# A change to a kernel

A Trainium2 kernel in raw Bass. Each change is traced through the code before it is run; then its result is given, and at the end why.

## The inputs

From the reference program:

~~~python
D_MODEL = 1024
BATCH = 1
SEQ = 512
DEPTH = 1
SB_HEADS = 8
SB_HEAD_DIM = 64
SB_WIDTH = SB_HEADS * SB_HEAD_DIM
Q_BLOCK = 128
CONV_WIDTH = D_MODEL // 2
CONV_K = 3
MEM_LEN = 256
MEM_HEADS = 4
MEM_HEAD_DIM = D_MODEL // MEM_HEADS
FFN_HIDDEN = -(-8 * D_MODEL // (3 * 256)) * 256
EPS = 1e-6
IN_SPLITS = (SB_WIDTH, SB_WIDTH, SB_WIDTH, CONV_WIDTH, CONV_WIDTH, CONV_WIDTH, D_MODEL, D_MODEL)
IN_WIDTH = sum(IN_SPLITS)
GRID_W = 64
CTX_LEN = 256
N_MIXERS = 2
N_MOD = 6
NORM_EPS = 1e-6
NA_HEADS = 16
NA_HEAD_DIM = D_MODEL // NA_HEADS
NA_WIN_H = 8
NA_WIN_W = 16
HY_FILTER_WIDTH = 64
HY_EMB_DIM = 33
HY_BANDS = (HY_EMB_DIM - 1) // 2
HY_SHORT_WIDTH = 3
HY_DECAY_TARGET = 1e-2
HY_SHORT_DECAY_PCT = 0.3
HY_LONG_DECAY_PCT = 1.5
D_FF = 2816
FFN_CONV_WIDTH = 3
_drawn_inputs = setup_inputs
def setup_inputs(seed=0):
    out = dict(first_inputs(seed))
    for name, value in second_inputs(seed + 1).items():
        if name != "x":
            out[name + "_2"] = value
    return out
def setup_inputs(seed=0):
    import zlib
    import numpy as np
    out = dict(_drawn_inputs(seed))
    spreads = {}
    factors = {'norm_mem_q': 8.0,
     'norm_mem_kv': 7.546,
     'l0_norm1_2': 8.0,
     'l0_na_q_gain_2': 8.0,
     'l0_na_k_gain_2': 8.0,
     'l0_na_rpb_2': 8.0,
     'l0_ffn_conv_b_2': 29.532,
     'l0_norm2_2': 7.713}
    for name, (base, spread) in spreads.items():
        noise = np.random.default_rng([zlib.crc32(name.encode()), seed]).standard_normal(out[name].shape)
        drawn = base * np.exp(spread * noise) if base else spread * noise
        out[name] = __import__('jax').numpy.asarray(drawn.astype(out[name].dtype))
    for name, factor in factors.items():
        out[name] = (out[name] * factor).astype(out[name].dtype)
    return out
~~~

## The kernel

This version passes the check below. Parts that the changes do not touch are left out, as marked.

~~~python
from contextlib import ExitStack
import numpy as np
import concourse.bass as bass
from concourse import mybir
F32 = mybir.dt.float32
F32R = mybir.dt.float32r
ACT = mybir.ActivationFunctionType
ALU = mybir.AluOpType
AX = mybir.AxisListType
P = 128
SEQ, MEM, CTX, D = 512, 256, 256, 1024
KT = D // P
TT = SEQ // P
SB_HEADS, SB_DIM = 8, 64
MEM_HEADS, MEM_DIM = 4, 256
# ... lines 16 to 20 left out
EPS = 1e-6
# ... lines 22 to 28 stand in the diff
          ("nup0", FH, 2048), ("ndown0", KT, FH * P), ("nup1", FH, 2048), ("ndown1", KT, FH * P)]
INPUTS = ["x", "mem", "norm_mix", "w_in", "conv_w", "w_branch_a", "w_branch_b", "w_mix_out", "norm_mem_q",
# ... lines 31 to 35 left out
    table, at = {}, 0
    for n, (name, units, size) in enumerate(LAYERS):
        after = LAYERS[n + 1][2] if n + 1 < len(LAYERS) else 0
# ... lines 39 to 52 left out
def first_apart(eng, n, base, body, split_done):
    if not split_done:
        over(eng, n, base, body)
# ... lines 56 to 67 stand in the diff
    c = np.zeros((P, C_ALL), np.float32)
# ... lines 69 to 84 left out
def program(nc, t, consts, out):
    tab = layer_table()
    n_units = sum(x[1] for x in tab.values())
    ctx = ExitStack()
    with ctx:
        base = 16512
        def place(name, off, shape, dt=F32):
            return nc.alloc_sbuf_tensor_at(name, shape, dt, offset=base + 4 * off)
        xT = place("xT", 0, [P, KT, SEQ])
        raw = [place(f"w_raw{s}", 4096 + 2048 * s, [P, 2048]) for s in range(2)]
        whi = [place(f"w_hi{s}", 8192 + 2048 * s, [P, 2048], F32R) for s in range(2)]
        wlo = [place(f"w_lo{s}", 12288 + 2048 * s, [P, 2048], F32R) for s in range(2)]
        h_hi = place("h_hi", 16384, [P, KT, SEQ], F32R)
        h_lo = place("h_lo", 20480, [P, KT, SEQ], F32R)
# ... lines 99 to 103 left out
        G = 26368
        ident = cst[:, C_IDENT:C_IDENT + P]
        one = cst[:, C_ONE:C_ONE + 1]
        eps = cst[:, C_EPS:C_EPS + 1]
# ... lines 108 to 110 left out
        sumsq = small[:, 8:16]
        std0 = small[:, 16:24]
        rstd0 = small[:, 24:32]
# ... lines 114 to 116 left out
        V_MIX, V_MQ, V_MKV, V_FFN, V_FIN, V_N1, V_N2, V_CONV, V_C, V_CC, V_QG, V_KG, V_CB = \
# ... lines 118 to 121 left out
        vcol = lambda n: vecA[:, n:n + 1]
        tb = [place("tb0", G + 9728, [P, 512]), place("tb1", G + 24064, [P, 512])]
        tb3 = [tb[0], place("tb3", G + 11776, [P, 512])]
        sq = place("sq", G + 10240, [P, 2, SEQ])
        sqacc = place("sqacc", G + 11264, [P, SEQ])
        xn = place("x_rows", G + 16384, [P, TT, D])
        rowsA = place("rowsA", G + 20480, [P, P])
        rowsB = place("rowsB", G + 20608, [P, P])
        junk = place("junk", 16384, [P, D])
        qk_hi = place("qk_hi", G + 0, [P, 8, SEQ], F32R)
        qk_lo = place("qk_lo", G + 4096, [P, 8, SEQ], F32R)
        v_hi = place("v_hi", G + 8192, [P, TT, 512], F32R)
# ... lines 134 to 156 stand in the diff
        vm_hi = place("vm_hi", G + 16384, [P, 2, D], F32R)
        vm_lo = place("vm_lo", G + 18432, [P, 2, D], F32R)
# ... lines 159 to 170 left out
        MOD_GROUPS = [(0, 1024, True), (1024, 1024, True), (2048, 2048, False), (4096, 2048, False)]
# ... lines 172 to 203 left out
        bias = [place(f"bias{b}", G + 22016 + 768 * b, [P, 3, 8, 32]) for b in range(2)]
# ... lines 205 to 216 left out
        ps = ctx.enter_context(nc.psum_tensor("ps", [P, 8, 512], F32))
        def bank(n, cols=512):
            return ps[:, n, 0:cols]
        def sem(name):
            return ctx.enter_context(nc.semaphore(name))
        w_dma = [sem(f"w_dma{s}") for s in range(2)]
        w_hi, w_lo, pe_done, evac = sem("w_hi"), sem("w_lo"), sem("pe_done"), sem("evac")
        cst_in, vec_in = sem("cst_in"), sem("vec_in")
        x_in = [sem(f"x_in{n}") for n in range(TT)]
        mc_in = [sem(f"mc_in{n}") for n in range(4)]
        cstr_done, vec_T, vec_sb = sem("cstr_done"), sem("vec_T"), sem("vec_sb")
        ss_x, std_x, rstd_x = sem("ss_x"), sem("std_x"), sem("rstd_x")
        xT_ps, xT_dve, xT_act = sem("xT_ps"), sem("xT_dve"), sem("xT_act")
        stat_ps, std_done, rstd_done, r_ps = sem("stat_ps"), sem("std_done"), sem("rstd_done"), sem("r_ps")
        ht, hhi, hlo = sem("ht"), sem("hhi"), sem("hlo")
        x_sq, x_acc = sem("x_sq"), sem("x_acc")
        split_hi = sem("split_hi")
# ... lines 234 to 240 stand in the diff
            "tri_ps", "wt_done", "wt_hi", "wt_lo", "pv_ps", "o_hi_done", "o_lo_done"))
        mc_ss, mc_std, mc_rstd, mc_scaled, mc_T, mc_hi, mc_lo = (sem(n) for n in (
            "mc_ss", "mc_std", "mc_rstd", "mc_scaled", "mc_T", "mc_hi", "mc_lo"))
        sig_done = sem("sig_done")
        br_step, mg_done, mg_hi = sem("br_step"), sem("mg_done"), sem("mg_hi")
# ... lines 246 to 259 left out
        bias_done = sem("bias_done")
        nv_ps, nv_hi, nv_lo = sem("nv_ps"), sem("nv_hi"), sem("nv_lo")
        ns_ps, ns_red, ns_max, ns_exp, ns_rden, ns_norm = (sem(n) for n in (
            "ns_ps", "ns_red", "ns_max", "ns_exp", "ns_rden", "ns_norm"))
        np_ps, np_h, np_l, no_ps, no_hi, no_lo = (sem(n) for n in ("np_ps", "np_h", "np_l", "no_ps", "no_hi", "no_lo"))
# ... lines 265 to 270 stand in the diff
            if 1 <= i <= 4:
                return [dict(j=i - 1, raw=k_raw, hi=k_hi, lo=k_lo, tmp=None, raw_c=kc_raw, hi_c=kc_hi, lo_c=kc_lo,
                             unit=i - 1, round=3 * (i - 1))]
            if 5 <= i <= 8:
                return [dict(j=i - 5, raw=q_raw, hi=q_hi, lo=q_lo, tmp=hsq, raw_c=None, hi_c=None, lo_c=None,
                             unit=i - 1, round=12 + 2 * (i - 5))]
# ... lines 277 to 312 left out
        def _(sp):
# ... lines 314 to 323 left out
            def pair_layer(name, w, col0=0, after_first=None):
                b, n, _, _ = tab[name]
                def body(i, s, last):
                    dst = raw[s][:, :].rearrange("p (k n) -> p k n", n=256)
                    load(b + i, s, [(dst[:, 4 * g:4 * g + 4, :], w[:, 4 * g:4 * g + 4, at(i * 256 + col0, 256)])
                                    for g in range(2)])
                    if after_first and i == 0:
                        after_first()
                over(sp, n, b, body)
            def two_layer(name, w, col_a, col_b):
                b, n, _, _ = tab[name]
                def body(i, s, last):
                    dst = raw[s][:, :].rearrange("p (k n) -> p k n", n=256)
                    load(b + i, s, [(dst[:, :, 128 * g:128 * g + 128], w[:, :, at(i * 128 + c, 128)])
                                    for g, c in enumerate((col_a, col_b))])
                over(sp, n, b, body)
            def down_layer(name, w, k0):
                b, n, _, _ = tab[name]
                def body(i, s, last):
                    dst = raw[s][:, 0:FH * P].rearrange("p (k n) -> p k n", n=P)
                    load(b + i, s, [(dst[:, lo:hi, :], w[:, k0 + lo:k0 + hi, at(i * 128, 128)])
# ... lines 345 to 355 stand in the diff
                s = (b + i) % 2
# ... lines 357 to 419 left out
        def _(act):
            act.dma_start(cst[:, :], consts).then_inc(cst_in, 16)
            def split_w(u, s, size):
                act.wait_ge(w_dma[s], 16 * u + (32 if s == 0 else 16))
                if not isinstance(u, int) or u >= 2:
                    act.wait_ge(pe_done, u - 1)
                act.activation(whi[s][:, 0:size], raw[s][:, 0:size], ACT.Copy).then_inc(w_hi, 1)
            def next_split(name, i, s, last):
                b, _, size, after = tab[name]
                if not last or after:
                    split_w(b + i + 1, 1 - s, after if last else size)
# ... lines 431 to 443 left out
            for n in range(TT):
# ... lines 445 to 447 left out
                act.activation(junk[:, :], xn[:, n, :], ACT.Square, accum_out=sumsq[:, n:n + 1]).then_inc(ss_x, 1)
            act.wait_ge(ss_x, TT)
            act.activation(std0[:, 0:4], sumsq[:, 0:4], ACT.Sqrt, bias=eps, scale=1.0 / D).then_inc(std_x, 1)
            for k in range(1, KT, 2):
                act.wait_ge(xT_ps, KT * (TT - 1) + k + 1)
# ... lines 453 to 458 stand in the diff
                next_split("qk", i, s, i == n - 1)
                act.wait_ge(pe_done, b + i + 1)
# ... lines 461 to 543 stand in the diff
                    act.wait_ge(evac, b + i + 1)
# ... lines 545 to 552 stand in the diff
                if i == 1:
# ... lines 554 to 557 left out
                if i < 4:
                    act.wait_ge(pe_done, b + i + 1)
# ... lines 560 to 567 stand in the diff
                next_split("mem_q", i, s, i == n - 1)
                act.wait_ge(pe_done, b + i + 1)
                for m in range(2):
                    act.activation(qm_hi[:, 2 * i + m, :], bank(2 * s + m), ACT.Copy,
                                   scale=MEM_DIM ** -0.5).then_inc(split_hi, 1)
# ... lines 573 to 578 left out
            def mem_exp(g):
                act.wait_ge(ms_max, g + 1)
                for n in range(TT):
                    act.activation(em[:, g % 2, n, :], ps[:, 2 * (g % 2) + n // 2, 256 * (n % 2):256 * (n % 2) + 256],
                                   ACT.Exp, bias=nmax[:, 4 * (g % 2) + n:4 * (g % 2) + n + 1],
                                   accum_out=den[:, 4 * (g % 2) + n:4 * (g % 2) + n + 1]).then_inc(ms_exp, 1)
            mem_exp(0)
            for g in range(MEM_HEADS):
# ... lines 587 to 589 left out
                    mem_out(g - 1)
# ... lines 591 to 596 stand in the diff
            def up(name, count):
                b, n, _, _ = tab[name]
                def body(i, s, last, split=True):
                    if split:
                        next_split(name, i, s, last)
                    act.wait_ge(pe_done, b + i + 1)
                    act.activation(sg[:, at(s), :], ps[:, 2 * s:2 * s + 1, :], ACT.Silu).then_inc(silu_done, 1)
                    act.wait_ge(af_done, count + i + 1)
                    act.activation(a_hi[:, at(i), :], af[:, at(s), :], ACT.Copy).then_inc(a_hi_done, 1)
                first_apart(act, n, b, body, not count)
            up("up0", 0)
# ... lines 608 to 613 stand in the diff
            act.activation(hc_hi[:, :, :], ctxT[:, :, :], ACT.Copy).then_inc(hc_h, 1)
            next_split("na_qkv", 0, tab["na_qkv"][0] % 2, False)
# ... lines 616 to 686 left out
            with act.Fori(1, 7, 2) as a:
                na_pair(a, 1)
# ... lines 689 to 694 stand in the diff
            high_parts_shifted(4, 24, tb)
            def up_conv(name, count):
                b, n, _, _ = tab[name]
                def body(i, s, last, split=True):
                    if split:
                        next_split(name, i, s, last)
                    act.wait_ge(pe_done, b + i + 1)
                    act.activation(gs[:, at(s), 1:1 + SEQ], ps[:, 2 * s + 1:2 * s + 2, :], ACT.Copy).then_inc(gs_done, 1)
                    act.wait_ge(gc_step, 3 * i + (3 * count + 3))
                    act.activation(gl[:, at(s), :], gc[:, at(s), :], ACT.Gelu, bias=vecA[:, at(i + (V_CB + count))]).then_inc(gl_done, 1)
                    act.wait_ge(gf_done, i + (count + 1))
                    act.activation(a_hi[:, at(i), :], gf[:, at(s), :], ACT.Copy).then_inc(ga_hi, 1)
# ... lines 707 to 714 left out
        def _(dve):
            v = nc.vector
            def split_w(u, s, size):
                dve.wait_ge(w_hi, u + 1)
                v.tensor_tensor(wlo[s][:, 0:size], raw[s][:, 0:size], whi[s][:, 0:size].bitcast(F32),
                                ALU.subtract).then_inc(w_lo, 1)
            def next_split(name, i, s, last):
                b, _, size, after = tab[name]
                if not last or after:
                    split_w(b + i + 1, 1 - s, after if last else size)
            def low(out, full, high):
                return v.tensor_tensor(out, full, high.bitcast(F32), ALU.subtract)
# ... lines 727 to 752 left out
            v.tensor_copy(vecB[:, 0:NB_ROWS], bank(1)[:, 0:NB_ROWS]).then_inc(vec_sb, 1)
# ... lines 754 to 762 stand in the diff
                next_split("qk", i, s, i == n - 1)
                for m in range(2):
                    j = 2 * i + m
                    dve.wait_ge(split_hi, j + 1)
# ... lines 767 to 778 stand in the diff
                s = (b + i) % 2
                next_split("conv_in", i, s, i == n - 1)
# ... lines 781 to 793 left out
            for i in range(n):
# ... lines 795 to 797 left out
                if i:
                    dve.wait_ge(evac, b + i)
# ... lines 800 to 802 left out
                for m in range(2):
# ... lines 804 to 862 stand in the diff
                s = (b + i) % 2
                next_split("branch", i, s, i == n - 1)
                dve.wait_ge(pe_done, b + i + 1)
# ... lines 866 to 872 left out
                for m in range(2):
                    j = 2 * i + m
                    dve.wait_ge(br_step, j + 1)
                    v.tensor_tensor(mg[:, m, :], mg[:, m, :], mt[:, m, :], ALU.add).then_inc(mg_done, 1)
                for m in range(2):
                    j = 2 * i + m
# ... lines 879 to 885 stand in the diff
                    dve.wait_ge(pe_done, b + i + 1)
                    for m in range(per):
                        x = xT[:, at(i * per + m), :]
# ... lines 889 to 893 left out
                    r.then_inc(evac, 1)
                    for m in range(0 if norm is None else per):
# ... lines 896 to 905 stand in the diff
# ... lines 906 to 912 left out
                if i < 4:
# ... lines 914 to 917 left out
                    last.then_inc(evac, 1)
                else:
# ... lines 920 to 926 stand in the diff
# ... lines 927 to 972 left out
                def body(i, s, last, split=True):
                    if split:
                        next_split(name, i, s, last)
                    dve.wait_ge(silu_done, count + i + 1)
                    v.tensor_tensor(af[:, at(s), :], ps[:, 2 * s + 1:2 * s + 2, :], sg[:, at(s), :], ALU.mult).then_inc(af_done, 1)
                    dve.wait_ge(a_hi_done, count + i + 1)
                    low(a_lo[:, at(i), :], af[:, at(s), :], a_hi[:, at(i), :]).then_inc(evac, 1)
# ... lines 980 to 1179 left out
        def _(pe):
            mm = nc.tensor.matmul
            def product(o, w_h, w_l, x_h, x_l, first, last, **kw):
                mm(o, w_h, x_h, start=first, stop=False, **kw)
                mm(o, w_h, x_l, start=False, stop=False, **kw)
                return mm(o, w_l, x_h, start=False, stop=last, **kw)
            def unit(u):
                pe.wait_ge(w_lo, u + 1)
                if not isinstance(u, int) or u >= 2:
                    pe.wait_ge(evac, u - 1)
# ... lines 1190 to 1215 left out
            def down_layer(name, source):
                b, n, _, _ = tab[name]
                def body(i, s, last, follow=False):
# ... lines 1219 to 1225 left out
                    r.then_inc(pe_done, 1)
                body(0, b % 2, False, follow=True)
                over(pe, n - 1, b + 1, lambda i, s, last: body(i + 1, s, last))
            def norm_stats(n, acc):
                pe.wait_ge(x_acc, acc)
                for q in range(TT):
                    last = mm(bank(7)[:, q:q + 1], sqacc[:, q * P:q * P + P], one, start=True, stop=True)
                last.then_inc(stat_ps, 1)
            def norm_spread(n):
                pe.wait_ge(rstd_done, n + 1)
                for q in range(TT):
                    last = nc.tensor.transpose(bank(6)[:, q * P:q * P + P], rstd[:, q:q + 1].to_broadcast([P, P]), ident)
                last.then_inc(r_ps, 1)
            def mod_group(group):
                first, cols, both = MOD_GROUPS[group]
# ... lines 1241 to 1258 left out
            pe.wait_ge(vec_in, 16 * 17)
# ... lines 1260 to 1281 stand in the diff
                    q_h, q_l = (x[rows, at(a), n * P:SEQ] for x in (qk_hi, qk_lo))
# ... lines 1283 to 1285 left out
                    mm(o, k_l, q_h, start=False, stop=False, skip_group_check=True)
# ... lines 1287 to 1337 stand in the diff
                s = (b + i) % 2
                unit(b + i)
                for m in range(2):
                    for br, (x_h, x_l) in enumerate(((qk_hi, qk_lo), (yb_hi, yb_lo))):
                        for k in range(4):
                            w = slice(256 * (4 * br + k) + 128 * m, 256 * (4 * br + k) + 128 * m + 128)
# ... lines 1344 to 1351 stand in the diff
                    norm_stats(0, 9)
                if i == 2:
                    norm_spread(0)
            pe.wait_ge(evac, b + n)
            for n in range(4):
                for j in range(4):
# ... lines 1358 to 1364 stand in the diff
            def mem_scores(g):
# ... lines 1366 to 1663 left out
~~~

## The check

Each version is built for the chip and then run in the instruction-level simulator with its race detector on. The run must end, and the outputs must be finite and agree with the reference within bounds. A version can fail by a data race, a semaphore race, a deadlock, NaN or inf, wrong values, a read of memory that it has not written, or a refusal by the build. The simulator fills memory that was never written with NaN and refuses most reads of bytes that still belong to an earlier tile. The race detector takes semaphore waits and drains, with what follows from them, as order. Queue order serves between TensorE's matmuls and transposes, except in the row-tile case below; on another engine it does not order a compute instruction's write after an earlier compute instruction's read, whatever the distance. It also counts as data races, when nothing orders them, two engines on one PSUM bank and 32-partition quadrant, reads included; two matmuls from different row tiles of one tiling mode into one bank and quadrant; and two Pool instructions in which different Q7 cores both read or both write the same 16 partitions, the cores being counted from each operand's start partition. A wait on an engine's compute instruction covers its earlier compute instructions. Most reads of SBUF or PSUM bytes last written under another tensor's name are refused, padding included.

## Change 1, to the kernel above

~~~diff
--- before.py
+++ after.py
@@ -22,7 +22,7 @@
 NEG = -1.0e30
 C_IDENT, C_TRI, C_ONES, C_MASK, C_ONE, C_EPS, C_HEADS, C_WIN = 0, 128, 256, 384, 512, 513, 514, 516
 C_ALL = C_WIN + 96
-LAYERS = [("qk", 4, 2048), ("v", 2, 2048), ("conv_in", 4, 2048), ("conv_gate", 2, 2048), ("gates", 8, 2048),
+LAYERS = [("v", 2, 2048), ("qk", 4, 2048), ("gates", 8, 2048), ("conv_in", 4, 2048), ("conv_gate", 2, 2048),
           ("branch", 4, 2048), ("mix", 4, 2048), ("mem_kv", 8, 2048), ("mem_q", 4, 2048), ("mem_o", 4, 2048),
           ("up0", FH, 2048), ("down0", KT, FH * P), ("up1", FH, 2048), ("down1", KT, FH * P),
           ("na_qkv", 12, 2048), ("na_o", 4, 2048),
@@ -56,12 +56,6 @@
         return
     body(0, base % 2, False, split=False)
     over(eng, n - 1, base + 1, lambda i, s, last: body(i + 1, s, last))
-def sb_heads(eng, body):
-    with eng.Fori(0, SB_HEADS // 2 - 1, 1) as a:
-        body(a * 2, a, 0, 2)
-        body(a * 2 + 1, a, 1, 2)
-    body(SB_HEADS - 2, SB_HEADS // 2 - 1, 0, 1)
-    body(SB_HEADS - 1, SB_HEADS // 2 - 1, 1, 0)
 def at(x, n=1):
     return bass.ds(x, n)
 def constants():
@@ -134,23 +128,21 @@
         v_lo = place("v_lo", G + 10240, [P, TT, 512], F32R)
         yb_hi = place("yb_hi", G + 12288, [P, 4, SEQ], F32R)
         yb_lo = place("yb_lo", G + 14336, [P, 4, SEQ], F32R)
-        vraw = place("vraw", G + 16384, [P, 4, SEQ])
-        usb = place("usb", G + 18432, [P, 2, SEQ])
-        cu = place("cu", G + 19456, [P, 2, 516])
-        cv = place("cv", G + 20488, [P, 4, SEQ])
-        ybf = place("ybf", G + 22536, [P, 2, SEQ])
-        sbT = [place(f"sbT{b}", G + 16384 + 5120 * b, [P, 1280]) for b in range(2)]
-        sbS = [place(f"sbS{b}", G + 17664 + 5120 * b, [P, 1280]) for b in range(2)]
-        sb_hi = [place(f"sb_hi{b}", G + 18944 + 5120 * b, [P, 1280], F32R) for b in range(2)]
-        sb_lo = [place(f"sb_lo{b}", G + 20224 + 5120 * b, [P, 1280], F32R) for b in range(2)]
+        cv = place("cv", G + 8192, [P, 4, SEQ])
+        usb = place("usb", G + 10240, [P, 2, SEQ])
+        ybf = place("ybf", G + 11264, [P, 2, SEQ])
+        cu = place("cu", G + 24576, [P, 2, 516])
+        sbT = place("sbT", G + 12288, [P, 1280])
+        sb_hi = place("sb_hi", G + 13568, [P, 1280], F32R)
+        sb_lo = place("sb_lo", G + 14848, [P, 1280], F32R)
         mn = place("mn", G + 8192, [P, 4, D])
         hm_hi = place("hm_hi", G + 2048, [P, KT, MEM], F32R)
         hm_lo = place("hm_lo", G + 6144, [P, KT, MEM], F32R)
         ctxT = place("ctxT", G + 24576, [P, KT, CTX])
-        mc_junk = place("mc_junk", G + 24576, [P, D])
+        mc_junk = place("mc_junk", G + 6144, [P, D])
         sig = place("sig", G + 16384, [P, 2, KT, SEQ])
-        mg = place("mg", G + 8192, [P, 2, SEQ])
-        mt = place("mt", G + 9216, [P, 2, SEQ])
+        mg = place("mg", G + 24576, [P, 2, SEQ])
+        mt = place("mt", G + 25600, [P, 2, SEQ])
         vmraw = place("vmraw", G + 0, [P, KT, MEM])
         km_hi = place("km_hi", G + 12288, [P, KT, MEM], F32R)
         km_lo = place("km_lo", G + 14336, [P, KT, MEM], F32R)
@@ -234,7 +226,7 @@
         usb_done, conv_step = sem("usb_done"), sem("conv_step")
         cu_zero = sem("cu_zero")
         ybf_done, yb_hi_done = sem("ybf_done"), sem("yb_hi_done")
-        vt_ps, vt_hi, vt_lo = sem("vt_ps"), sem("vt_hi"), sem("vt_lo")
+        vt_ps, vt_hi, vt_lo, vm_hi_done = sem("vt_ps"), sem("vt_hi"), sem("vt_lo"), sem("vm_hi_done")
         z_ps, z_abs, z_exp, z_ln, sp_done, sp_hi, sp_lo = (sem(n) for n in (
             "z_ps", "z_abs", "z_exp", "z_ln", "sp_done", "sp_hi", "sp_lo"))
         tri_ps, wt_done, wt_hi, wt_lo, pv_ps, o_hi_done, o_lo_done = (sem(n) for n in (
@@ -265,6 +257,9 @@
         gs_zero, gs_done, gc_step, gl_done, gf_done, ga_hi = (sem(n) for n in (
             "gs_zero", "gs_done", "gc_step", "gl_done", "gf_done", "ga_hi"))
         out_T, out_sb, out_dma = sem("out_T"), sem("out_sb"), sem("out_dma")
+        sb_scores = ps[:, 4:7, :].rearrange("p b n -> p (b n)")[:, 0:1280]
+        def v_banks(s):
+            return ps[:, 2 * s:2 * s + 2, :].rearrange("p b (q n) -> p (b q) n", q=2)
         def hstat(with_context):
             return bank(6)[:, 0:24 if with_context else 16]
         def head_jobs(i):
@@ -345,11 +340,11 @@
                                     for lo, hi in ((0, 6), (6, FH))])
                 over(sp, n, b, body)
             w_in = weights("w_in")
-            pair_layer("qk", w_in, 0, after_first=lambda: vector_loads(sp))
-            pair_layer("v", w_in, 1024)
+            pair_layer("v", w_in, 1024, after_first=lambda: vector_loads(sp))
+            pair_layer("qk", w_in, 0)
+            two_layer("gates", w_in, 3072, 4096)
             two_layer("conv_in", w_in, 1536, 2560)
             pair_layer("conv_gate", w_in, 2048)
-            two_layer("gates", w_in, 3072, 4096)
             b, n, _, _ = tab["branch"]
             w_a, w_b = weights("w_branch_a"), weights("w_branch_b")
             for i in range(n):
@@ -453,6 +448,12 @@
                 act.activation(xT[:, k, :], bank(k), ACT.Copy).then_inc(xT_act, 1)
             split_w(0, 0, 2048)
             high_parts(0)
+            b, n, _, _ = tab["v"]
+            for i in range(n):
+                s = (b + i) % 2
+                next_split("v", i, s, i == n - 1)
+                act.wait_ge(pe_done, b + i + 1)
+                act.activation(v_hi[:, :, 256 * i:256 * i + 256], v_banks(s), ACT.Copy).then_inc(vt_hi, 1)
             b, n, _, _ = tab["qk"]
             for i in range(n):
                 s = (b + i) % 2
@@ -461,83 +462,63 @@
                 for m in range(2):
                     act.activation(qk_hi[:, 2 * i + m, :], bank(2 * s + m), ACT.Copy,
                                    scale=SB_DIM ** -0.5 if i < 2 else 1.0).then_inc(split_hi, 1)
-            b, n, _, _ = tab["v"]
-            for i in range(n):
-                next_split("v", i, (b + i) % 2, i == n - 1)
+            def sb_front(g):
+                act.wait_ge(z_ps, g + 1)
+                if g:
+                    act.wait_ge(wt_lo, g)
+                act.activation(sbT[:, :], sb_scores, ACT.Abs).then_inc(z_abs, 1)
+                act.wait_ge(z_abs, g + 1)
+                act.activation(sbT[:, :], sbT[:, :], ACT.Exp, scale=-1.0).then_inc(z_exp, 1)
+                act.wait_ge(z_exp, g + 1)
+                act.activation(sbT[:, :], sbT[:, :], ACT.Ln, bias=1.0).then_inc(z_ln, 1)
+            act.preload_act_table_set("natural_log_exp_and_others")
+            b, n, _, _ = tab["gates"]
+            sb_front(0)
+            split_w(b + 1, (b + 1) % 2, 2048)
+            for i in range(SB_HEADS):
+                act.wait_ge(tri_ps, i + 1)
+                act.activation(sbT[:, :], sb_scores, ACT.Exp).then_inc(wt_done, 1)
+                if i + 1 < SB_HEADS:
+                    sb_front(i + 1)
+                act.wait_ge(pv_ps, i + 1)
+                rows = slice(64 * (i % 2), 64 * (i % 2) + 64)
+                act.activation(qk_hi[rows, i // 2, :], bank(7)[rows, :], ACT.Copy).then_inc(o_hi_done, 1)
+                if i + 1 < SB_HEADS:
+                    split_w(b + i + 2, (b + i) % 2, 2048)
+            act.preload_act_table(ACT.Sigmoid)
             b, n, _, _ = tab["conv_in"]
             for i in range(n):
                 s = (b + i) % 2
                 next_split("conv_in", i, s, i == n - 1)
                 act.wait_ge(pe_done, b + i + 1)
                 act.activation(usb[:, i % 2, :], bank(2 * s), ACT.Copy).then_inc(usb_done, 1)
+                for j in (2 * i, 2 * i + 1):
+                    act.wait_ge(evac, tab["gates"][0] + j + 1)
+                    act.activation(sig[:, :, j, :], sig[:, :, j, :], ACT.Sigmoid).then_inc(sig_done, 1)
             b, n, _, _ = tab["conv_gate"]
             for i in range(n):
                 next_split("conv_gate", i, (b + i) % 2, i == n - 1)
                 for m in range(2):
                     act.wait_ge(ybf_done, 2 * i + m + 1)
                     act.activation(yb_hi[:, 2 * i + m, :], ybf[:, m, :], ACT.Copy).then_inc(yb_hi_done, 1)
-            for n in range(TT):
-                act.wait_ge(vt_ps, n + 1)
-                act.activation(v_hi[:, n, :], bank(n), ACT.Copy).then_inc(vt_hi, 1)
-            def sb_scores(half):
-                return ps[:, 3 * half:3 * half + 3, :].rearrange("p b n -> p (b n)")[:, 0:1280]
-            def sb_front(g, half):
-                act.wait_ge(z_ps, g + 1)
-                if not isinstance(g, int) or g >= 2:
-                    act.wait_ge(wt_lo, g - 1)
-                act.activation(sbT[half][:, :], sb_scores(half), ACT.Abs).then_inc(z_abs, 1)
-                act.wait_ge(z_abs, g + 1)
-                act.activation(sbT[half][:, :], sbT[half][:, :], ACT.Exp, scale=-1.0).then_inc(z_exp, 1)
-                act.wait_ge(z_exp, g + 1)
-                act.activation(sbT[half][:, :], sbT[half][:, :], ACT.Ln, bias=1.0).then_inc(z_ln, 1)
-            def sb_weights(g, half):
-                act.wait_ge(tri_ps, g + 1)
-                act.activation(sbT[half][:, :], sb_scores(half), ACT.Exp).then_inc(wt_done, 1)
-            def sb_head(i, a, half, ahead):
-                if ahead == 2:
-                    sb_front(i + 2, half)
-                act.wait_ge(pv_ps, i + 1)
-                rows = slice(64 * half, 64 * half + 64)
-                act.activation(qk_hi[rows, at(a), :], ps[rows, 6 + half:7 + half, :], ACT.Copy).then_inc(o_hi_done, 1)
-                if ahead:
-                    sb_weights(i + 1, 1 - half)
-            act.preload_act_table_set("natural_log_exp_and_others")
-            sb_front(0, 0)
-            sb_front(1, 1)
-            sb_weights(0, 0)
-            sb_heads(act, sb_head)
-            act.wait_ge(pv_ps, SB_HEADS)
+            act.wait_ge(evac, b + n)
             for n in range(4):
                 rows = t["mem" if n < 2 else "ctx_2"].rearrange("b (n p) d -> (b n) p d", p=P)
                 act.dma_start(mn[:, n, :], rows[n % 2]).then_inc(mc_in[n], 16)
-            b, n, _, _ = tab["gates"]
-            def gates(i, s, last):
-                next_split("gates", i, s, last)
-                act.wait_ge(evac, b + i + 1)
-                act.activation(sig[:, :, at(i), :], sig[:, :, at(i), :], ACT.Sigmoid).then_inc(sig_done, 1)
-            gates(0, b % 2, False)
-            for n in range(4):
-                act.wait_ge(mc_in[n], 16)
-                if n:
-                    act.wait_ge(mc_ss, n)
-                act.activation(mc_junk[:, :], mn[:, n, :], ACT.Square,
-                               accum_out=sumsq[:, 4 + n:5 + n]).then_inc(mc_ss, 1)
-            act.wait_ge(mc_ss, 4)
-            act.activation(std0[:, 4:8], sumsq[:, 4:8], ACT.Sqrt, bias=eps, scale=1.0 / D).then_inc(mc_std, 1)
-            for i in (1, 2):
-                gates(i, (b + i) % 2, False)
-                for k in range(4 * i - 4, 4 * i):
-                    act.wait_ge(mc_T, k + 1)
-                    act.activation(hm_hi[:, k, :], bank(4 + k % 4, MEM), ACT.Copy, scale=vcol(V_MKV + k)).then_inc(mc_hi, 1)
-            over(act, KT - 3, b + 3, lambda i, s, last: gates(i + 3, s, last))
             b, n, _, _ = tab["branch"]
             for i in range(n):
                 next_split("branch", i, (b + i) % 2, i == n - 1)
                 for m in range(2):
                     act.wait_ge(mg_done, 2 * i + m + 1)
                     act.activation(h_hi[:, 2 * i + m, :], mg[:, m, :], ACT.Copy).then_inc(mg_hi, 1)
-            def squares(name, per):
-                act.preload_act_table(ACT.Sqrt)
+                if i in (1, 2):
+                    for r in (2 * i - 2, 2 * i - 1):
+                        act.wait_ge(mc_in[r], 16)
+                        if r:
+                            act.wait_ge(mc_ss, r)
+                        act.activation(mc_junk[:, :], mn[:, r, :], ACT.Square,
+                                       accum_out=sumsq[:, 4 + r:5 + r]).then_inc(mc_ss, 1)
+            def squares(name, per, after=None):
                 b, n, _, _ = tab[name]
                 def body(i, s, last):
                     next_split(name, i, s, last)
@@ -545,8 +526,18 @@
                     for m in range(per):
                         act.activation(sq[:, at(m if per == 2 else s, 1), :], xT[:, at(i * per + m), :],
                                        ACT.Square).then_inc(x_sq, 1)
+                    if after:
+                        after(i)
                 over(act, n, b, body)
-            squares("mix", 2)
+            def mc_high(i):
+                if i in (1, 2):
+                    for k in range(4 * i - 4, 4 * i):
+                        act.wait_ge(mc_T, k + 1)
+                        act.activation(hm_hi[:, k, :], bank(4 + k % 4, MEM), ACT.Copy, scale=vcol(V_MKV + k)).then_inc(mc_hi, 1)
+            act.preload_act_table(ACT.Sqrt)
+            act.wait_ge(mc_ss, 4)
+            act.activation(std0[:, 4:8], sumsq[:, 4:8], ACT.Sqrt, bias=eps, scale=1.0 / D).then_inc(mc_std, 1)
+            squares("mix", 2, after=mc_high)
             b, n, _, _ = tab["mem_kv"]
             for i in range(n):
                 s = (b + i) % 2
@@ -560,8 +551,8 @@
                     for m in range(2):
                         act.activation(km_hi[:, 2 * i + m, :], bank(2 * s + m, MEM), ACT.Copy).then_inc(split_hi, 1)
             for n in range(4):
-                act.wait_ge(vt_ps, TT + n + 1)
-                act.activation(vm_hi[:, n // 2, 512 * (n % 2):512 * (n % 2) + 512], bank(n), ACT.Copy).then_inc(vt_hi, 1)
+                act.wait_ge(vt_ps, n + 1)
+                act.activation(vm_hi[:, n // 2, 512 * (n % 2):512 * (n % 2) + 512], bank(n), ACT.Copy).then_inc(vm_hi_done, 1)
             b, n, _, _ = tab["mem_q"]
             for i in range(n):
                 s = (b + i) % 2
@@ -591,6 +582,7 @@
                 act.wait_ge(mp_ps, g + 1)
                 act.activation(pt_hi[:, :, :], ps[:, 4:6, :], ACT.Copy).then_inc(mp_hi, 1)
             mem_out(MEM_HEADS - 1)
+            act.preload_act_table(ACT.Sqrt)
             squares("mem_o", 2)
             next_split("up0", 0, tab["up0"][0] % 2, False)
             norm_high(1)
@@ -608,6 +600,7 @@
             b, n, _, _ = tab["down0"]
             over(act, n, b, lambda i, s, last: next_split("down0", i, s, last))
             up("up1", FH)
+            act.preload_act_table(ACT.Sqrt)
             squares("down1", 1)
             norm_std(2)
             act.wait_ge(hc_t, KT)
@@ -689,6 +682,7 @@
                 na_pair(a + 1, 0)
             na_pair(7, 1, last=True)
             na_out(7, 1, NA_HEADS)
+            act.preload_act_table(ACT.Sqrt)
             squares("na_o", 2)
             next_split("nup0", 0, tab["nup0"][0] % 2, False)
             norm_std(4)
@@ -754,9 +748,15 @@
             dve.wait_ge(vec_sb, 2)
             dve.wait_ge(xT_dve, 4)
             dve.wait_ge(xT_act, 4)
-            v.memset(cu[:, :, 0:2], 0.0).then_inc(cu_zero, 1)
             dve.wait_ge(r_ps, 1)
             norm_apply(0, V_MIX)
+            b, n, _, _ = tab["v"]
+            for i in range(n):
+                s = (b + i) % 2
+                next_split("v", i, s, i == n - 1)
+                dve.wait_ge(vt_hi, i + 1)
+                cols = slice(256 * i, 256 * i + 256)
+                low(v_lo[:, :, cols], v_banks(s), v_hi[:, :, cols]).then_inc(evac, 1)
             b, n, _, _ = tab["qk"]
             for i in range(n):
                 s = (b + i) % 2
@@ -767,12 +767,34 @@
                     last = v.scalar_tensor_tensor(qk_lo[:, j, :], bank(2 * s + m), SB_DIM ** -0.5 if i < 2 else 1.0,
                                                   qk_hi[:, j, :].bitcast(F32), ALU.mult, ALU.subtract)
                 last.then_inc(evac, 1)
-            b, n, _, _ = tab["v"]
-            for i in range(n):
-                s = (b + i) % 2
-                next_split("v", i, s, i == n - 1)
+            def sb_softplus(g):
+                dve.wait_ge(z_ln, g + 1)
+                v.scalar_tensor_tensor(sbT[:, :], sb_scores, 0.0, sbT[:, :], ALU.max, ALU.add).then_inc(sp_done, 1)
+                if g:
+                    dve.wait_ge(pv_ps, g)
+                dve.wait_ge(sp_done, g + 1)
+                v.tensor_copy(sb_hi[:, :], sbT[:, :]).then_inc(sp_hi, 1)
+                dve.wait_ge(sp_hi, g + 1)
+                low(sb_lo[:, :], sbT[:, :], sb_hi[:, :]).then_inc(sp_lo, 1)
+            b, n, _, _ = tab["gates"]
+            sb_softplus(0)
+            split_w(b + 1, (b + 1) % 2, 2048)
+            for i in range(SB_HEADS):
+                dve.wait_ge(wt_done, i + 1)
+                v.tensor_copy(sb_hi[:, :], sbT[:, :]).then_inc(wt_hi, 1)
+                dve.wait_ge(wt_hi, i + 1)
+                low(sb_lo[:, :], sbT[:, :], sb_hi[:, :]).then_inc(wt_lo, 1)
+                s = (b + i) % 2
                 dve.wait_ge(pe_done, b + i + 1)
-                v.tensor_copy(vraw[:, 2 * i:2 * i + 2, :], ps[:, 2 * s:2 * s + 2, :]).then_inc(evac, 1)
+                v.tensor_copy(sig[:, :, i, :], ps[:, 2 * s:2 * s + 2, :]).then_inc(evac, 1)
+                if i + 1 < SB_HEADS:
+                    sb_softplus(i + 1)
+                dve.wait_ge(o_hi_done, i + 1)
+                rows = slice(64 * (i % 2), 64 * (i % 2) + 64)
+                low(qk_lo[rows, i // 2, :], bank(7)[rows, :], qk_hi[rows, i // 2, :]).then_inc(o_lo_done, 1)
+                if i + 1 < SB_HEADS:
+                    split_w(b + i + 2, (b + i) % 2, 2048)
+            v.memset(cu[:, :, 0:2], 0.0).then_inc(cu_zero, 1)
             b, n, _, _ = tab["conv_in"]
             dve.wait_ge(cu_zero, 1)
             for i in range(n):
@@ -804,59 +826,6 @@
                     dve.wait_ge(yb_hi_done, 2 * i + m + 1)
                     last = low(yb_lo[:, 2 * i + m, :], ybf[:, m, :], yb_hi[:, 2 * i + m, :])
                 last.then_inc(evac, 1)
-            for n in range(TT):
-                dve.wait_ge(vt_hi, n + 1)
-                low(v_lo[:, n, :], bank(n), v_hi[:, n, :]).then_inc(vt_lo, 1)
-            def sb_softplus(g, half):
-                z = ps[:, 3 * half:3 * half + 3, :].rearrange("p b n -> p (b n)")[:, 0:1280]
-                dve.wait_ge(z_ln, g + 1)
-                v.scalar_tensor_tensor(sbS[half][:, :], z, 0.0, sbT[half][:, :], ALU.max, ALU.add).then_inc(sp_done, 1)
-            def sb_split(g, half):
-                if not isinstance(g, int) or g >= 2:
-                    dve.wait_ge(pv_ps, g - 1)
-                dve.wait_ge(sp_done, g + 1)
-                v.tensor_copy(sb_hi[half][:, :], sbS[half][:, :]).then_inc(sp_hi, 1)
-                dve.wait_ge(sp_hi, g + 1)
-                low(sb_lo[half][:, :], sbS[half][:, :], sb_hi[half][:, :]).then_inc(sp_lo, 1)
-            def sb_weights(g, half):
-                dve.wait_ge(wt_done, g + 1)
-                v.tensor_copy(sb_hi[half][:, :], sbT[half][:, :]).then_inc(wt_hi, 1)
-                dve.wait_ge(wt_hi, g + 1)
-                low(sb_lo[half][:, :], sbT[half][:, :], sb_hi[half][:, :]).then_inc(wt_lo, 1)
-            def sb_head(i, a, half, ahead):
-                if ahead == 2:
-                    sb_softplus(i + 2, half)
-                dve.wait_ge(o_hi_done, i + 1)
-                rows = slice(64 * half, 64 * half + 64)
-                low(qk_lo[rows, at(a), :], ps[rows, 6 + half:7 + half, :], qk_hi[rows, at(a), :]).then_inc(o_lo_done, 1)
-                if ahead == 2:
-                    sb_split(i + 2, half)
-                if ahead:
-                    sb_weights(i + 1, 1 - half)
-            for g in range(2):
-                sb_softplus(g, g)
-                sb_split(g, g)
-            sb_weights(0, 0)
-            sb_heads(dve, sb_head)
-            b, n, _, _ = tab["gates"]
-            def gates(i, s, last):
-                next_split("gates", i, s, last)
-                dve.wait_ge(pe_done, b + i + 1)
-                v.tensor_copy(sig[:, :, at(i), :], ps[:, 2 * s:2 * s + 2, :].rearrange("p b (o n) -> p b o n", o=1)).then_inc(evac, 1)
-            gates(0, b % 2, False)
-            dve.wait_ge(mc_std, 1)
-            v.reciprocal(rstd0[:, 4:8], std0[:, 4:8]).then_inc(mc_rstd, 1)
-            dve.wait_ge(mc_rstd, 1)
-            for n in range(4):
-                v.tensor_scalar(mn[:, n, :], mn[:, n, :], rstd0[:, 4 + n:5 + n], None, ALU.mult).then_inc(mc_scaled, 1)
-            for i in (1, 2):
-                gates(i, (b + i) % 2, False)
-                for k in range(4 * i - 4, 4 * i):
-                    dve.wait_ge(mc_hi, k + 1)
-                    v.scalar_tensor_tensor(hm_lo[:, k, :], bank(4 + k % 4, MEM), vcol(V_MKV + k), hm_hi[:, k, :].bitcast(F32),
-                                           ALU.mult, ALU.subtract)
-                    v.tensor_copy(ctxT[:, k, :], ps[:, 4 + k % 4, 256:512]).then_inc(mc_lo, 1)
-            over(dve, KT - 3, b + 3, lambda i, s, last: gates(i + 3, s, last))
             b, n, _, _ = tab["branch"]
             dve.wait_ge(sig_done, KT)
             for i in range(n):
@@ -879,7 +848,7 @@
                     dve.wait_ge(mg_hi, j + 1)
                     last = low(h_lo[:, j, :], mg[:, m, :], h_hi[:, j, :])
                 last.then_inc(evac, 1)
-            def update(name, per, norm=None, gate=None):
+            def update(name, per, norm=None, gate=None, after=None):
                 b, n, _, _ = tab[name]
                 def body(i, s, last):
                     next_split(name, i, s, last)
@@ -896,10 +865,24 @@
                         dve.wait_ge(x_sq, i * per + (KT * norm + m + 1))
                         dve.wait_ge(x_acc, i * per + ((KT + 1) * norm + m + 1))
                         v.tensor_tensor(sqacc[:, :], sqacc[:, :], sq[:, m if per == 2 else s, :], ALU.add).then_inc(x_acc, 1)
+                    if after:
+                        after(i)
                 if norm is not None:
                     v.memset(sqacc[:, :], 0.0).then_inc(x_acc, 1)
                 over(dve, n, b, body)
-            update("mix", 2, 0)
+            def mc_low(i):
+                if i in (1, 2):
+                    for k in range(4 * i - 4, 4 * i):
+                        dve.wait_ge(mc_hi, k + 1)
+                        v.scalar_tensor_tensor(hm_lo[:, k, :], bank(4 + k % 4, MEM), vcol(V_MKV + k), hm_hi[:, k, :].bitcast(F32),
+                                               ALU.mult, ALU.subtract)
+                        v.tensor_copy(ctxT[:, k, :], ps[:, 4 + k % 4, 256:512]).then_inc(mc_lo, 1)
+            dve.wait_ge(mc_std, 1)
+            v.reciprocal(rstd0[:, 4:8], std0[:, 4:8]).then_inc(mc_rstd, 1)
+            dve.wait_ge(mc_rstd, 1)
+            for n in range(4):
+                v.tensor_scalar(mn[:, n, :], mn[:, n, :], rstd0[:, 4 + n:5 + n], None, ALU.mult).then_inc(mc_scaled, 1)
+            update("mix", 2, 0, after=mc_low)
             b, n, _, _ = tab["mem_kv"]
             for i in range(n):
                 s = (b + i) % 2
@@ -920,7 +903,7 @@
                     dve.wait_ge(pe_done, b + i + 1)
                     v.tensor_copy(vmraw[:, 2 * i - 8:2 * i - 6, :], ps[:, 2 * s:2 * s + 2, 0:MEM]).then_inc(evac, 1)
             for n in range(4):
-                dve.wait_ge(vt_hi, TT + n + 1)
+                dve.wait_ge(vm_hi_done, n + 1)
                 low(vm_lo[:, n // 2, 512 * (n % 2):512 * (n % 2) + 512], bank(n),
                     vm_hi[:, n // 2, 512 * (n % 2):512 * (n % 2) + 512]).then_inc(vt_lo, 1)
             b, n, _, _ = tab["mem_q"]
@@ -1260,22 +1243,24 @@
             nc.tensor.transpose(bank(0)[:, 0:NA_ROWS], rowsA[0:NA_ROWS, :], ident[0:NA_ROWS, 0:NA_ROWS]).then_inc(vec_T, 1)
             nc.tensor.transpose(bank(1)[:, 0:NB_ROWS], rowsB[0:NB_ROWS, :], ident[0:NB_ROWS, 0:NB_ROWS]).then_inc(vec_T, 1)
             pe.wait_ge(vec_sb, 2)
-            pair_layer("qk", h_hi, h_lo, arrive=lambda k: pe.wait_ge(hlo, k + 1))
-            pair_layer("v", h_hi, h_lo)
-            pair_layer("conv_in", h_hi, h_lo)
-            pair_layer("conv_gate", h_hi, h_lo)
-            b, n, _, _ = tab["conv_gate"]
-            pe.wait_ge(evac, b + n)
-            for n in range(TT):
-                for j in range(4):
-                    last = nc.tensor.transpose(bank(n)[:, j * P:j * P + P], vraw[:, j, n * P:n * P + P], ident)
-                last.then_inc(vt_ps, 1)
-            pe.wait_ge(vt_lo, TT)
+            b, n, _, _ = tab["v"]
+            for i in range(n):
+                s = (b + i) % 2
+                unit(b + i)
+                for k in range(KT):
+                    if i == 0:
+                        pe.wait_ge(hlo, k + 1)
+                    for q in range(TT):
+                        tokens, w = slice(q * P, q * P + P), slice(256 * k, 256 * k + 256)
+                        last = product(ps[:, 2 * s + q // 2, 256 * (q % 2):256 * (q % 2) + 256], h_hi[:, k, tokens], h_lo[:, k, tokens],
+                                       whi[s][:, w], wlo[s][:, w], k == 0 and q % 2 == 0, k == KT - 1, skip_group_check=True)
+                last.then_inc(pe_done, 1)
+            pair_layer("qk", h_hi, h_lo)
             pe.wait_ge(cstr_done, 1)
             zat = [0, 512, 1024, 896]
             zlen = [512, 384, 256, 128]
+            z = ps[:, 4:7, :].rearrange("p b n -> p (b n)")
             def score(a, half):
-                z = ps[:, 3 * half:3 * half + 3, :].rearrange("p b n -> p (b n)")
                 rows = slice(64 * half, 64 * half + 64)
                 for n in (0, 1, 3, 2):
                     o = z[:, zat[n]:zat[n] + zlen[n]]
@@ -1287,51 +1272,54 @@
                 for n in (0, 1, 3, 2):
                     last = mm(z[:, zat[n]:zat[n] + P], r_ident, r_mask, start=False, stop=False, skip_group_check=True)
                 last.then_inc(z_ps, 1)
-            def later(half, g):
-                z = ps[:, 3 * half:3 * half + 3, :].rearrange("p b n -> p (b n)")
+            def later(g):
                 pe.wait_ge(sp_lo, g)
                 for n in (0, 1, 3, 2):
-                    for s in (sb_hi[half], sb_lo[half]):
+                    for s in (sb_hi, sb_lo):
                         for j in range(n, TT):
                             w = r_tri if j == n else r_ones
                             last = mm(z[:, zat[n] + (j - n) * P:zat[n] + zlen[n]], w, s[:, zat[j]:zat[j] + zlen[j]],
                                       start=False, stop=j == TT - 1, skip_group_check=True)
                 last.then_inc(tri_ps, 1)
-            def values(a, half, g):
+            def values(a, g):
                 pe.wait_ge(wt_lo, g)
+                if g >= 2:
+                    pe.wait_ge(o_lo_done, g - 1)
                 for n in range(TT):
                     w = [x[:, n, at(a * P, P)] for x in (v_hi, v_lo)]
-                    x = [s[half][:, zat[n]:zat[n] + zlen[n]] for s in (sb_hi, sb_lo)]
-                    last = product(bank(6 + half)[:, n * P:SEQ], w[0], w[1], x[0], x[1], n == 0, n == TT - 1)
+                    x = [s[:, zat[n]:zat[n] + zlen[n]] for s in (sb_hi, sb_lo)]
+                    last = product(bank(7)[:, n * P:SEQ], w[0], w[1], x[0], x[1], n == 0, n == TT - 1)
                 last.then_inc(pv_ps, 1)
+            def beside(u, k0, k1):
+                if k0 == 0:
+                    unit(u)
+                for k in range(k0, k1):
+                    for m in range(2):
+                        w = slice(256 * k + 128 * m, 256 * k + 128 * m + 128)
+                        last = product(bank(2 * (u % 2) + m), whi[u % 2][:, w], wlo[u % 2][:, w], h_hi[:, k, :], h_lo[:, k, :],
+                                       k == 0, k == KT - 1)
+                if k1 == KT:
+                    last.then_inc(pe_done, 1)
+            b = tab["gates"][0]
+            beside(b, 0, 2)
+            pe.wait_ge(evac, b)
             score(0, 0)
-            score(0, 1)
-            later(0, 1)
-            for i in range(SB_HEADS):
-                a, half = divmod(i, 2)
-                if i + 2 < SB_HEADS:
-                    pe.wait_ge(wt_done, i + 1)
-                    score(a + 1, half)
-                if i >= 2:
-                    pe.wait_ge(o_lo_done, i - 1)
-                values(a, half, i + 1)
-                if i + 1 < SB_HEADS:
-                    later(1 - half, i + 2)
-            b, n, _, _ = tab["gates"]
-            for i in range(3):
-                if i == 0:
-                    pe.wait_ge(wt_done, SB_HEADS)
+            beside(b, 2, KT)
+            later(1)
+            for i in range(SB_HEADS - 1):
+                beside(b + i + 1, 0, 2)
+                pe.wait_ge(wt_done, i + 1)
+                score((i + 1) // 2, (i + 1) % 2)
+                values(i // 2, i + 1)
+                beside(b + i + 1, 2, KT)
+                later(i + 2)
+            b, n, _, _ = tab["conv_in"]
+            beside(b, 0, 4)
+            values((SB_HEADS - 1) // 2, SB_HEADS)
+            beside(b, 4, KT)
+            for i in range(1, n):
                 pair_unit(b + i, (b + i) % 2, h_hi, h_lo)
-                if i == 1:
-                    pe.wait_ge(mc_scaled, 4)
-                    pe.wait_ge(o_lo_done, SB_HEADS)
-                for k in range(4 * i - 4, 4 * i) if i else ():
-                    if k >= 4:
-                        pe.wait_ge(mc_lo, k - 3)
-                    for n in range(4):
-                        last = nc.tensor.transpose(bank(4 + k % 4)[:, n * P:n * P + P], mn[:, n, k * P:k * P + P], ident)
-                    last.then_inc(mc_T, 1)
-            over(pe, KT - 3, b + 3, lambda i, s, last: pair_unit(b + 3 + i, s, h_hi, h_lo))
+            pair_layer("conv_gate", h_hi, h_lo)
             b, n, _, _ = tab["branch"]
             pe.wait_ge(o_lo_done, SB_HEADS)
             for i in range(n):
@@ -1344,8 +1332,20 @@
                             last = product(bank(4 * br + 2 * s + m), whi[s][:, w], wlo[s][:, w], x_h[:, k, :], x_l[:, k, :],
                                            k == 0, k == 3)
                 last.then_inc(pe_done, 1)
-            pair_layer("mix", h_hi, h_lo, arrive=lambda k: pe.wait_ge(evac, tab["branch"][0] + k // 2 + 1))
+            b, n, _, _ = tab["mix"]
+            pair_unit(b, b % 2, h_hi, h_lo, arrive=lambda k: pe.wait_ge(evac, tab["branch"][0] + k // 2 + 1))
+            for i in range(1, n):
+                pair_unit(b + i, (b + i) % 2, h_hi, h_lo)
+                if i == 1:
+                    pe.wait_ge(mc_scaled, 4)
+                for k in range(4 * i - 4, 4 * i) if i < 3 else ():
+                    if k >= 4:
+                        pe.wait_ge(mc_lo, k - 3)
+                    for r in range(4):
+                        last = nc.tensor.transpose(bank(4 + k % 4)[:, r * P:r * P + P], mn[:, r, k * P:k * P + P], ident)
+                    last.then_inc(mc_T, 1)
             b, n, _, _ = tab["mem_kv"]
+            pe.wait_ge(mc_lo, KT)
             for i in range(n):
                 pair_unit(b + i, (b + i) % 2, hm_hi, hm_lo, MEM)
                 if i == 0:
@@ -1358,7 +1358,7 @@
                     f = 4 * (n % 2) + j
                     last = nc.tensor.transpose(bank(n)[:, j * P:j * P + P], vmraw[:, f, P * (n // 2):P * (n // 2) + P], ident)
                 last.then_inc(vt_ps, 1)
-            pe.wait_ge(vt_lo, TT + 4)
+            pe.wait_ge(vt_lo, 4)
             pair_layer("mem_q", h_hi, h_lo, arrive=lambda k: pe.wait_ge(hlo, KT + k + 1))
             b, n, _, _ = tab["mem_q"]
             pe.wait_ge(evac, b + n)
~~~

### Trace

1. The diff, hunk by hunk.
 - LAYERS: v takes units 0-1, qk 2-5, gates 6-13, conv_in 14-17, conv_gate 18-19. branch stays at 20, mix at 24.
 - `sb_heads` is removed.
 - Placements: cv, usb, ybf, cu, one sbT/sb_hi/sb_lo set, mc_junk, mg and mt move; vraw and sbS go.
 - Semaphores and helpers: `vm_hi_done`, `sb_scores` (banks 4-6), `v_banks`.
 - SP: load order follows LAYERS.
 - ACT: v split, stick-breaking beside gates, sigmoid in conv_in, mn DMA after conv_gate, squares of mn in branch, hm_hi in mix; table preloads move.
 - DVE: the matching moves; mn scaling just before `update("mix", ...)`, `mc_low` inside it.
 - PE: v computed token-major, `beside`, one score set, values in bank 7, mn transposes in mix i=1,2; vt counts lose TT.

2. Unit counts. 2+4+8+4+2 = 20, as before, so later parities hold. SP loads v, qk, gates, conv_in, conv_gate, which is the LAYERS order. Each v unit adds one `evac` through `low(v_lo...)`, each qk unit one, each gates unit one through the sig copy. `unit(u)` waits `evac >= u-1`, which these supply.

3. v in PSUM. Unit 0 uses banks 0-1, with two q blocks of 256 columns in each. `start` is true at k=0 for q=0 and q=2 only. The Trainium skill's PSUM page says such a start clears the bits of the whole bank, and a later matmul without it overwrites where the bit is clear. So q=1 overwrites on its first matmul and then accumulates, and at k=1 all blocks add. Sound.

4. Could the new head loop deadlock? First trip: PE runs `beside(6,0,2)`, waits `evac >= 6`, runs score 0, finishes unit 6, and waits `sp_lo >= 1`. ACT front 0 and DVE softplus 0 supply that, and both then split unit 7. `later(1)` gives tri_ps 1, ACT gives wt_done 1, DVE gives wt_lo 1. PE meanwhile needs `w_lo >= 8` and `evac >= 6` for unit 7, both met; score 1 needs wt_done 1, and values 1 needs wt_lo 1. DVE copies sig 0 after pe_done 7, then needs z_ln 2, which ACT gives after wt_lo 1. Middle trip i=3: unit 10 needs w_lo 11, split at the end of trip 2, and evac 9, given by the sig copy of trip 2. Last: trip 6 splits unit 14, the first conv_in unit, and values 8 waits wt_lo 8 and o_lo_done 7. No cycle appears.

5. Is the single buffer set reused safely? sbT is rewritten by Abs after `wt_lo >= g`. sb_hi takes softplus after `pv_ps >= g`, and takes weights after wt_done, which follows tri_ps. Bank 7 is rewritten for g after `o_lo_done >= g-1`. Scores are rewritten after wt_done. These waits close the reuse.

6. Overlays before mix, in words past G. cv [8192,10240) lies on v_hi; usb and ybf [10240,12288) lie on v_lo. usb is written after pe_done 15, and values(8) is issued before that matmul. The first cv write is in omitted lines. yb [12288,16384) lies on sbT/sb_hi/sb_lo, whose last PE read is also values(8). mn is loaded after `act.wait_ge(evac, b + n)` for conv_gate, by which time cv and ybf are finished with.

7. mc_junk [6144,7168) lies on qk_lo blocks 4-5. The branch reads `x_l[:, k, :]` for k below 4, so [4096,6144) only. mg and mt [24576,26624) lie on cu, finished with by then; ctxT takes those bytes in mix after mg has been read. Those pairs do not meet.

8. What shares bytes with mn while mn now lives into mix? `mn = place("mn", G + 8192, [P, 4, D])` covers [8192,12288): row 2 is [10240,11264), row 3 is [11264,12288). Unchanged lines place `sq` at G + 10240 with 1024 words and `sqacc` at G + 11264 with 512 words. Thus sq is exactly row 2, and sqacc is the first 512 columns of row 3. The old code scaled and transposed mn in the gates layer, before `update("mix", 2, 0)` began. The new code does both against live sq and sqacc.

9. First meeting. DVE runs `v.tensor_scalar(mn[:, n, :], mn[:, n, :], rstd0[:, 4 + n:5 + n], ...)` for n=0..3, reading and writing row 3 last. It then enters `update("mix", 2, 0, after=mc_low)`, whose first emitted instruction is `v.memset(sqacc[:, :], 0.0).then_inc(x_acc, 1)`. Does anything order the two? DVE never waits on mc_scaled, and no other wait or drain lies between them. Both are on VectorE, where queue order does not order a write after an earlier read under the detector. So the memset's write of [11264,11776) races the scaling of row 3.

10. Second meeting. At mix i=0, ACT waits `evac >= 25` and writes sq m=0,1 over row 2. PE transposes `mn[:, r, k * P:k * P + P]` at i=1 after unit(25), which needs w_lo 26 and evac 24, plus `mc_scaled >= 4`. The w_hi 26 behind w_lo 26 comes from `next_split`, before those squares on ACT. Nothing orders the squares against the transposes. DVE's sqacc accumulation at i=0 is likewise unordered with the reads of row 3.

11. Does the memset at least precede the transposes? Yes: w_lo 26 comes after it on DVE. So on every schedule PE reads row 3, columns 0-511, as bytes last written under sqacc. With that read the memory and context values for tokens in row 3 are destroyed. It comes later in time than step 9.

12. Remaining places. `vm_hi_done` counts 1-4 and vt_ps 1-4 match the new waits. mc_T banks 4-7 were evacuated by branch (evac 24), and mem_kv waits `mc_lo >= KT`. The sigmoid waits `evac >= 6 + j + 1` and sig_done reaches 8 before branch. No fault is visible there.

13. Weighing. The head pipeline holds, but mn has been carried into the layer whose sq and sqacc occupy the same bytes. The unordered memset after the scaling of row 3 is met first, followed by unordered ACT and DVE writes against PE reads; the foreign-name read at the transposes comes after. The forecast is a data race.

Verdict before the run: it fails with a data race (chance of passing: 3 in 100).

### Result

The version failed with a data race.

~~~text
RaceCondition: Single-core race (core 0)
WRITE(yb_hi_76) without proper synchronization with prior op READ(yb_hi_76) which is PE instruction #1499, but this WRITE is only synchronized with PE instructions through #1478.
Prior Instruction I-5998 :  PE Matmult out=[dt.float32@ps_set+2048:[[4096, 128], [1, 512]]] in=[dt.float32r@yb_hi_76_set+1024:[[2048, 128], [1, 512]], dt.float32r@w_lo0_54_set+1536:[[2048, 128], [1, 128]]] start_tensor_calc=False stop_tensor_calc=False tile_size=(128, 128) tile_position=(0, 0) 
Current Instruction I-1057 : ACT Activation wait:S[ybf_done]>=3 out=[dt.float32r@yb_hi_76_set+1024:[[2048, 128], [1, 512]]] in=[dt.float32@ybf_80_set:[[1024, 128], [1, 512]], 0, 1, 0] func=ActivationFunctionType.Copy  update:S[yb_hi_done]++1
~~~

## Trying a fix

The ACT write is `yb_hi[:, 2, :]` at conv_gate i=1, m=0 (`ybf_done` >= 3). The earlier PE read, into word 2048 (bank 4) with `w_lo0` column 1536, is branch unit 20, br=1, k=2, m=0. `unit(20)` asks only `evac` >= 19, which is conv_gate's first unit. Change 1 removed PE's wait for `evac` 20 with the v transposes, so branch can read yb too early. One wait before branch supplies 20 and also covers `yb_lo`. Steps 8 to 11 hold separately: `mn` meets `sq` and `sqacc`. Moving `mn` to [6144,10240) avoids both; `hm_lo` then takes [4096,6144), dead after branch, and `mc_junk` takes the dead K blocks at 2048. This keeps the new schedule and leaves every other use of `sq` alone.

~~~diff
--- before.py
+++ after.py
@@ -136,9 +136,9 @@
         sb_hi = place("sb_hi", G + 13568, [P, 1280], F32R)
         sb_lo = place("sb_lo", G + 14848, [P, 1280], F32R)
-        mn = place("mn", G + 8192, [P, 4, D])
+        mn = place("mn", G + 6144, [P, 4, D])
         hm_hi = place("hm_hi", G + 2048, [P, KT, MEM], F32R)
-        hm_lo = place("hm_lo", G + 6144, [P, KT, MEM], F32R)
+        hm_lo = place("hm_lo", G + 4096, [P, KT, MEM], F32R)
         ctxT = place("ctxT", G + 24576, [P, KT, CTX])
-        mc_junk = place("mc_junk", G + 6144, [P, D])
+        mc_junk = place("mc_junk", G + 2048, [P, D])
         sig = place("sig", G + 16384, [P, 2, KT, SEQ])
         mg = place("mg", G + 24576, [P, 2, SEQ])
@@ -1323,4 +1323,5 @@
             b, n, _, _ = tab["branch"]
             pe.wait_ge(o_lo_done, SB_HEADS)
+            pe.wait_ge(evac, b)
             for i in range(n):
                 s = (b + i) % 2
~~~

`evac` reaches 20 from conv_gate without help from branch, so the wait orders every yb read and cannot close a cycle. The moved `mn` ends at 10240, where `sq` begins, and `hm_lo` is written only after branch has read `qk_lo`. Remaining risks are left-out placements that use [4096,6144) during mem_kv, and the left-out `over`, which must give `mc_high` and `mc_low` plain integer indices. Both seem likely to be harmless. Chance of passing: 73 in 100.

The patched version passed the check.

The patched version passed, but it was not run on a chip. The wait for `evac` 20 cures the branch race. It also holds unit 20's `br` 0 products, which read no yb; a wait just before the first `br` 1 product would leave those of `m` 0 free. The three moved placements were not tested alone, and [4096,6144) rested on left-out lines. One claim is false: `pe.wait_ge(evac, b + n)` asked for 12, since conv_gate was units 10-11.

## Why change 1 failed

The deciding rule comes from the Trainium skill's overview: engines run in parallel and are ordered only by semaphores. Before the change, the removed wait and the layer order both protected yb: conv_gate was units 10-11 and eight gates units followed, so branch's `evac` >= 19 covered it. A chip could be harmed too: PE could take leftover `sbT` or `sb_hi` bytes (not run).

The trace in hindsight. The forecast was right, but by a wrong cause: steps 8 to 11 decided it on `mn` under `sq` and `sqacc`, while the run stopped in branch on `yb_hi`. Step 6 checked yb only against old readers, never its own read in branch, and step 1 omits the removed wait.

Step 12, "No fault is visible there", passes over branch's unordered read. Step 13, "is met first", is false: branch precedes mix. Step 8, "does both against live sq and sqacc", is false for the scaling: it stands before `update("mix", ...)`, whose memset is the first write to `sqacc` there. Step 11, "the memory and context values for tokens in row 3", is false: `"mem" if n < 2 else "ctx_2"` makes row 3 context only.

The overlap is real in the printed placements, but no run showed it by itself; the patched version lacks it, with `mn` at G + 6144. Step 6 left the first `cv` write to omitted lines.

To carry over. When a reordering removes a block that held a cross-engine wait, or puts a layer straight before its reader, list what the wait or the distance ordered, and check that each read in the next layer is still ordered, by some wait, after the write it needs: a wait on `evac >= u-1` leaves out unit u-1's own results.
